# A change to a kernel

A Trainium2 kernel in Tile. Each change is traced through the code before it is run; then its result is given, and at the end why.

## The inputs

From the reference program:

~~~python
D_MODEL = 2048
BATCH = 1
SEQ = 256
DEPTH = 2
HEAD_DIM = 128
MIX_WIDTH = 2048
Q_BLOCK = 128
ROPE_THETA = 10000.0
EPS = 1e-6
MASKED = -1e30
FORCED = 1e9
NSA_HEADS = 8
NSA_KV_GROUPS = 2
NSA_CMP_LEN = 32
NSA_CMP_STRIDE = 16
NSA_CMP_HIDDEN = 256
NSA_SEL_LEN = 64
NSA_SEL_TOPN = 16
NSA_WINDOW = 512
DIFF_HEADS = 4
DIFF_QK_DIM = 64
DIFF_V_DIM = 128
DSA_HEADS = 12
DSA_KV_HEADS = 4
IDX_HEADS = 16
IDX_DIM = 64
DSA_TOPK_MAX = 256
MEM_HEADS = 4
MEM_LEN = 256
EVEN_SPLITS = (
    NSA_HEADS * HEAD_DIM,
    6 * NSA_KV_GROUPS * HEAD_DIM,
    NSA_HEADS * 3,
    NSA_HEADS * HEAD_DIM,
    DIFF_HEADS * 2 * DIFF_QK_DIM,
    DIFF_HEADS * 2 * DIFF_QK_DIM,
    DIFF_HEADS * DIFF_V_DIM,
    DIFF_HEADS * DIFF_V_DIM,
    MEM_HEADS * HEAD_DIM,
    MEM_HEADS * HEAD_DIM,
)
EVEN_IN = sum(EVEN_SPLITS)
ODD_IN = sum(ODD_SPLITS)
N_GROUPS = 4
GROUP_WIDTH = D_MODEL // N_GROUPS
HEAD_DIM_2 = 64
N_HEADS = GROUP_WIDTH // HEAD_DIM_2
RET_CHUNK = 128
HGRN_CHUNK = 32
def setup_inputs(seed=0):
    out = dict(first_inputs(seed))
    for name, value in second_inputs(seed + 1).items():
        if name != "x":
            out[name + "_2"] = value
    return out
def setup_inputs(seed=0):
    import zlib
    import numpy as np
    out = dict(_drawn_inputs(seed))
    spreads = {}
    factors = {'mem_norm_gain': 8.0,
     'mem_qk_gain': 6.76,
     'nsa_qk_gain': 4.892,
     'diff_qk_gain': 2.739,
     'diff_lambda': 3.585,
     'diff_subln_gain': 3.161,
     'dsa_qk_gain': 7.308,
     'mlstm_conv_b_2': 17.848,
     'mlstm_i_bias_2': 8.0,
     'rwkv_k_k_2': 64.0,
     'rwkv_ln_b_2': 13.369,
     'norm_post_mix_2': 2.727,
     'norm_post_ffn_2': 3.017,
     'hgrn_lb_logits_2': 4.503,
     'hgrn_norm_w_2': 4.988,
     'mlstm_norm_w_2': 7.411,
     'rwkv_w_up_2': 4.309,
     'rwkv_k_a_2': 4.41,
     'rwkv_ln_w_2': 5.288}
    for name, (base, spread) in spreads.items():
        noise = np.random.default_rng([zlib.crc32(name.encode()), seed]).standard_normal(out[name].shape)
        drawn = base * np.exp(spread * noise) if base else spread * noise
        out[name] = jnp.asarray(drawn.astype(out[name].dtype))
    for name, factor in factors.items():
        out[name] = (out[name] * factor).astype(out[name].dtype)
    return out
~~~

## The kernel

This version passes the check below. Parts that the changes do not touch are left out, as marked.

~~~python
import math
from contextlib import ExitStack, contextmanager
import numpy as np
import concourse.bacc as bacc
import concourse.bass as bass
import concourse.tile as tile
from concourse import bass_utils, mybir
FT = mybir.dt.float32
FR = mybir.dt.float32r
BF = mybir.dt.bfloat16
I32 = mybir.dt.int32
AF = mybir.ActivationFunctionType
OP = mybir.AluOpType
AX = mybir.AxisListType
PSUM = bass.MemoryType.PSUM
P = 128
T = 256
D = 2048
EPS = 1e-6
BIG = -1e30
def rope_tables(pos, half):
    inv = 10000.0 ** (-np.arange(half, dtype=np.float64) / half)
    ang = pos.astype(np.float64)[:, None] * inv[None, :]
    c, s = np.cos(ang).astype(np.float32), np.sin(ang).astype(np.float32)
    return np.concatenate([c, c], 1), np.concatenate([-s, s], 1)
def by_token(a):
    return np.ascontiguousarray(a.reshape(2, P, -1).transpose(1, 0, 2)).reshape(P, -1)
class Slab:
    def __init__(self):
        self.parts, self.at, self.n = [], {}, 0
    def add(self, name, a):
        a = np.asarray(a)
        if a.shape[0] < P:
            a = np.concatenate([a, np.zeros((P - a.shape[0], a.shape[1]), a.dtype)], 0)
        self.at[name] = (self.n, a.shape[1])
        self.parts.append(a.astype(np.float32, copy=False))
        self.n += a.shape[1]
    def array(self):
        return np.ascontiguousarray(np.concatenate(self.parts, 1))
def const0():
    s = Slab()
    i = np.arange(P)
    s.add("ones", np.ones((P, P)))
    s.add("pair", i[:, None] // 64 == i[None, :] // 64)
    c, sn = rope_tables(np.arange(T), 32)
    s.add("cos64", by_token(c))
    s.add("sin64", by_token(sn))
    for n, v in (("eps", EPS), ("one", 1.0), ("log1024", 10 * math.log(2.0))):
        s.add(n, np.full((P, 1), v))
    return s
# ... lines 51 to 80 left out
def decay_table():
    lg = np.log1p(-np.exp2(-5.0 - np.arange(8, dtype=np.float32))).astype(np.float32)
    rel = np.arange(T)[None, :] - np.arange(P)[:, None]
    d = np.exp(lg[:, None, None] * np.maximum(rel, 0).astype(np.float32)[None]) * (rel >= 0)
    return np.ascontiguousarray(d.transpose(1, 0, 2).astype(np.float32).reshape(P, -1))
SHARED = dict(X=4, xt=8, yt=4, wraw=3, whi=3, wlo=3, rows=3, ss=2, R=1, diag=1, tmp=2, etmp=1, tok=2, y=2, small=14, esmall=12, col=2)
FIRST = dict(g4=10, soft=3, softT=3, mk=2, mv=2, tq=1, k1=3, vc=1, w2=1, grow=1, kcT=1, hT=1, sc=2, gate=2, wi=2,
             pick=2, lam=1, lamv=1)
SECOND = dict(r2=16, g2=12, r1=4, a3=2, vf=2, mx=1, lora=1, nmu=1, mid=4, st=1, rtab=2, gate=3, den=2)
BANKS1 = dict(m=(0, 1, 2, 3), t=(5, 6), e=(4,), x=(5, 6), o=(7,))
BANKS_MIX = dict(m=(0, 1, 2), t=(3, 4), r=(3, 4), x=(5, 6), o=(7,))
BANKS_FFN = dict(m=(0, 1, 2, 3, 4, 5), t=(6, 7), x=(6, 7))
class Later:
    def __init__(self, make):
        self.make, self.made = make, {}
    def __getitem__(self, i):
        if i not in self.made:
            self.made[i] = self.make(i)
        return self.made[i]
def halves(x):
    return [x[:, m] for m in range(2)]
class Emitter:
    def __init__(self, tc, st, a, gains):
        self.tc, self.nc, self.a = tc, tc.nc, a
        self.sp = st.enter_context(tc.tile_pool(name="sp", bufs=1))
        self.ps = st.enter_context(tc.tile_pool(name="ps", bufs=1, space=PSUM))
        self.alias, self.banks = {}, {}
        self.dp = st.enter_context(tc.tile_pool(name="dp", bufs=2, space=bass.MemoryType.DRAM))
        self.at, self.tags = {}, {}
        self.side = iter(())
        self.load_slab(self.sp, "gains", gains)
        w = self.small(1)
        self.nc.vector.memset(w, 0.0)
        self.nc.scalar.activation(w, w, AF.Exp)
    def load_slab(self, pool, name, slab):
        tl = pool.tile([P, slab.n], FT, name=name)
        self.nc.sync.dma_start(tl, self.a[name])
        for k, (o, n) in slab.at.items():
            self.at[k] = tl[:, o : o + n]
    def scope(self, st, name, tags):
        self.lp, self.tags = st.enter_context(self.tc.tile_pool(name=name, bufs=1)), tags
    def c(self, name):
        return self.at[name]
    @contextmanager
    def using(self, **alias):
        old, self.alias = self.alias, {**self.alias, **alias}
        yield
        self.alias = old
    def on_the_way(self):
        return self.using(x="e", tmp="etmp", small="esmall")
    def t(self, shape, tag, dt=FT):
        tag = self.alias.get(tag, tag)
        pool, n = (self.lp, self.tags[tag]) if tag in self.tags else (self.sp, SHARED[tag])
        return pool.tile(shape, dt, tag=tag, bufs=n, name=tag)
    def phase(self, **banks):
        self.banks, self.turn = banks, {k: 0 for k in banks}
    def bank(self, use="x"):
        use = self.alias.get(use, use)
        use = use if use in self.banks else "x"
        b = self.banks[use][self.turn[use] % len(self.banks[use])]
        self.turn[use] += 1
        return self.ps.tile([P, 512], FT, tag=f"b{b}", name=f"b{b}")
    def small(self, n, tag="small"):
        return self.t([P, 16], tag)[:, :n]
    def weights(self, src, j, n):
        nc = self.nc
        raw = self.t([P, 1024], "wraw")[:, : j * n].rearrange("p (j c) -> p j c", j=j)
        hi = self.t([P, 1024], "whi", FR)[:, : j * n].rearrange("p (j c) -> p j c", j=j)
        lo = self.t([P, 1024], "wlo", FR)[:, : j * n].rearrange("p (j c) -> p j c", j=j)
        nc.sync.dma_start(raw, src.rearrange("(j p) c -> p j c", p=P))
        nc.scalar.copy(hi, raw)
        nc.vector.tensor_sub(lo, raw, hi.bitcast(FT))
        return hi, lo
    def mm3(self, out, l, r, start, stop, **kw):
        for i, (x, y) in enumerate(((0, 0), (0, 1), (1, 0))):
            self.nc.tensor.matmul(out, l[x], r[y], start=start and i == 0, stop=stop and i == 2, **kw)
    def by_tokens(self, xg, w, c0, n):
        out = [self.bank("m") for _ in range(2)]
        j = min(16, 1 << int(math.log2(1024 // n)))
        for k in range(0, 16, j):
            wt = self.weights(w[k * P : (k + j) * P, c0 : c0 + n], j, n)
            for i in range(j):
                kt = k + i
                for m in range(2):
                    x = self.x_part(xg, kt, slice(m * P, m * P + P))
                    self.mm3(out[m][:, :n], x, [q[:, i] for q in wt], kt == 0, kt == 15)
            next(self.side, None)
        return [o[:, :n] for o in out]
# ... lines 169 to 182 left out
    def by_channels1(self, xg, w, c0, n):
        out = self.bank("m")[:n, :T]
        wt = None
        j = 8
        for kt in range(16):
            if kt % j == 0:
                wt = self.weights(w[kt * P : (kt + j) * P, c0 : c0 + n], j, n)
            self.mm3(out, [q[:, kt % j] for q in wt], self.x_part(xg, kt), kt == 0, kt == 15)
        return out
    def turned_back(self, xg, w, c0, n):
        p = self.t([P, 512], "tok")[:n, :T]
        self.nc.scalar.copy(p, self.by_channels1(xg, w, c0, n))
        ps = self.bank()
        res = [ps[:, m * P : m * P + n] for m in range(2)]
        self.transposes(res, [p[:, m * P : m * P + P] for m in range(2)])
        return res
    def group_block(self, yg, w, k0, cb):
        ps = [self.bank("m") for _ in range(2)]
        for k in range(0, 4, 2):
            wt = self.weights(w[k0 + k * P : k0 + (k + 2) * P, cb * 512 : cb * 512 + 512], 2, 512)
            for i in range(2):
                for m in range(2):
                    self.mm3(ps[m], [q[:, k + i, m * P : m * P + P] for q in yg],
                             [q[:, i] for q in wt], k + i == 0, k + i == 3)
        return ps
    def out_group(self, yg, w, k0, dst, first):
        for cb in range(4):
            ps = self.group_block(yg, w, k0, cb)
            for m in range(2):
                if first:
                    self.nc.scalar.copy(dst[cb][m], ps[m])
                else:
                    self.nc.vector.tensor_add(dst[cb][m], ps[m], dst[cb][m])
    def pair(self, tag="xt"):
        return [self.t([P, 4, T], tag, FR) for _ in range(2)]
    def split(self, dst, src, scale=None):
        nc = self.nc
        hi, lo = dst
        if scale is None:
            nc.scalar.copy(hi, src)
            nc.vector.tensor_sub(lo, src, hi.bitcast(FT))
        else:
            nc.scalar.activation(hi, src, AF.Identity, scale=scale)
            nc.vector.scalar_tensor_tensor(lo, src, scale, hi.bitcast(FT), OP.mult, OP.subtract)
    def transposes(self, out, srcs):
        for o, s in zip(out, srcs):
            n = s.shape[0]
            self.nc.tensor.transpose(o, s, self.c("ident")[:n, :n])
    def x_pairs(self, X, gain, tag="xt", apart=0):
        pairs = Later(lambda g: self.pair(tag))
        def put(kt, rows, ps):
            self.split([q[:, kt % 4, rows] for q in pairs[kt // 4]], ps, gain[:, kt : kt + 1])
        def one(gm):
            g, m = gm
            ps = self.bank("t").rearrange("p (a b) -> p a b", a=4)
            for i in range(4):
                self.transposes([ps[:, i]], [X[g][m][:, i * P : i * P + P]])
            for i in range(4):
                put(4 * g + i, slice(m * P, m * P + P), ps[:, i])
# ... lines 242 to 258 left out
    def x_part(self, xg, kt, rows=slice(None)):
        g = kt // 4
        if isinstance(xg, Later) and kt % 4 == 0:
            xg[g], xg[min(g + 1, 3)]
        return [q[:, kt % 4, rows] for q in xg[g]]
    def row_scale_of(self, X):
        rows = Later(lambda i: self.row_scale(self.squares(X)))
        return Later(lambda n: rows[0][n])
    def squares(self, X, tag="ss"):
        ss = self.t([P, 2, 4], tag)
        for g in range(4):
            for m in range(2):
                junk = self.t([P, 512], "tmp")
                self.nc.scalar.activation(junk, X[g][m], AF.Square, accum_out=ss[:, m, g : g + 1])
        return ss
    def rsqrt(self, out, v, tmp, by=None):
        nc = self.nc
        y = out.bitcast(I32)
        nc.vector.tensor_scalar(y, v.bitcast(I32), 1, None, OP.logical_shift_right)
        nc.vector.tensor_scalar(y, y, -1, 0x5F3759DF, OP.mult, OP.add)
        nc.vector.tensor_scalar(v, v, -0.5, None, OP.mult)
        for _ in range(3):
            nc.vector.tensor_mul(tmp, out, out)
            nc.vector.tensor_mul(tmp, tmp, v)
            nc.vector.scalar_tensor_tensor(out, tmp, 1.5, out, OP.add, OP.mult)
        if by is not None:
            nc.vector.tensor_scalar(out, out, by, None, OP.mult)
    def row_scale(self, ss):
        nc = self.nc
        st = self.t([P, 7, 2], "rows")
        nc.vector.tensor_reduce(st[:, 5], ss, AX.X, OP.add)
        nc.vector.tensor_scalar(st[:, 5], st[:, 5], 1.0 / D, EPS, OP.mult, OP.add)
        self.rsqrt(st[:, 0], st[:, 5], st[:, 6])
        nc.vector.tensor_scalar(st[:, 1], st[:, 0], -1.0, None, OP.mult)
        nc.vector.tensor_mul(st[:, 2], st[:, 0], st[:, 0])
        nc.vector.tensor_scalar(st[:, 3], st[:, 2], 1.0 / 128, None, OP.mult)
        nc.vector.tensor_scalar(st[:, 4], st[:, 2], 1.0 / 64, None, OP.mult)
        return {n: st[:, i] for i, n in enumerate(("r", "-r", "rr", "rr128", "rr64"))}
    def spread_rows(self, r):
        nc = self.nc
        ps = self.bank()
        for m in range(2):
            d = self.t([P, P], "diag")
            nc.vector.tensor_scalar(d, self.c("ident"), r[:, m : m + 1], None, OP.mult)
            nc.tensor.matmul(ps[:, m * P : m * P + P], self.c("ones"), d, start=True, stop=True)
        R = self.t([P, T], "R")
        nc.scalar.copy(R, ps[:, :T])
        return R
    def head_scale(self, src, nh, dh, rows=None, m=0, n=P, eps=EPS):
        nc = self.nc
        sq = self.t([P, 512], "tmp")[:n, : nh * dh]
        nc.scalar.activation(sq, src, AF.Square)
        f, v, t = (self.small(nh)[:n] for _ in range(3))
        nc.vector.tensor_reduce(v, sq.rearrange("p (h d) -> p h d", h=nh), AX.X, OP.add)
        nc.vector.tensor_scalar(v, v, rows[f"rr{dh}"][:, m : m + 1] if rows else 1.0 / dh, eps, OP.mult, OP.add)
        self.rsqrt(f, v, t, rows["r"][:, m : m + 1] if rows else None)
        return f
    def gain_tables(self, tag, gain, cos, sin, dh, into=None):
        nc = self.nc
        n = cos.shape[1] // dh
        ab = self.t([P, 2, n, dh], tag) if into is None else into
        a, b = ab[:, 0], ab[:, 1]
        c3, s3 = (q.rearrange("p (m d) -> p m d", m=n) for q in (cos, sin))
        for m in range(n):
            nc.vector.tensor_mul(a[:, m], c3[:, m], gain)
            nc.vector.tensor_mul(
                b[:, m].rearrange("p (x y) -> p x y", x=2), s3[:, m].rearrange("p (x y) -> p x y", x=2),
                gain.rearrange("p (x y) -> p x y", x=2)[:, ::-1])
        return a, b
    def rope(self, dst, src, ct, st, nh, dh):
        nc = self.nc
        n = src.shape[0]
        tmp = self.t([P, 512], "tmp")[:n, : nh * dh]
        s3 = src.rearrange("p (h d) -> p h d", h=nh)
        half = dh // 2
        nc.vector.tensor_mul(dst.rearrange("p (h d) -> p h d", h=nh), s3, ct.unsqueeze(1).to_broadcast([n, nh, dh]))
        nc.vector.tensor_mul(
            tmp.rearrange("p (h x d) -> p h x d", h=nh, x=2),
            src.rearrange("p (h x d) -> p h x d", h=nh, x=2)[:, :, ::-1],
            st.rearrange("p (x d) -> p x d", x=2).unsqueeze(1).to_broadcast([n, nh, 2, half]))
        nc.vector.tensor_add(dst, dst, tmp)
    def soft(self, items, nk, fs):
        nc = self.nc
        n = len(items)
        ps = self.bank()[:, : n * nk]
        for i, (l, r, masks) in enumerate(items):
            o = i * nk
            for x, (ml, mr, mc) in enumerate(masks):
                w = mr.shape[1]
                nc.tensor.matmul(ps[:, o + mc : o + mc + w], ml, mr, start=x == 0, stop=False, skip_group_check=True)
            nc.tensor.matmul(ps[:, o : o + nk], l, r, start=not masks, stop=True, skip_group_check=True)
        ps3 = ps.rearrange("p (h k) -> p h k", h=n)
# ... lines 351 to 358 left out
    def turned(self, pt, nk):
        n = pt.shape[1]
        k = nk // P
        ps = self.bank()[:, : n * nk].rearrange("p (h k t) -> p h k t", h=n, k=k)
        for i in range(n):
            for j in range(k):
                self.transposes([ps[:, i, j]], [pt[:, i, j * P : j * P + P]])
        tt = self.t([P, 512], "softT")[:, : n * nk].rearrange("p (h k t) -> p h k t", h=n, k=k)
        self.nc.scalar.copy(tt, ps)
        return tt
    def values(self, out, tt, i, vs):
        k = tt.shape[2]
        for j in range(k):
            self.nc.tensor.matmul(out, tt[:, i, j], vs[j], start=j == 0, stop=j == k - 1)
    def y_turn(self, yg, m, y, scale=None):
        ps = self.bank().rearrange("p (a b) -> p a b", a=4)
        for j in range(4):
            self.transposes([ps[:, j]], [y[:, j * P : j * P + P]])
        if scale is None or scale.shape[1] == 1:
            self.split([q[:, :, m * P : m * P + P] for q in yg], ps, scale)
        else:
            for j in range(4):
                self.split([q[:, j, m * P : m * P + P] for q in yg], ps[:, j], scale[:, j : j + 1])
    def reci(self, src, n, by=None):
        nc = self.nc
        o = self.small(n)
        nc.vector.reciprocal(o, src)
        if by is not None:
            nc.vector.tensor_mul(o, o, by)
        return o
    def load_rows(self, src, tag):
        def make(g):
            x = self.t([P, 2, 512], tag)
            self.nc.sync.dma_start(x, src[:, g * 512 : g * 512 + 512].rearrange("(m p) c -> p m c", p=P))
            return halves(x)
        return Later(make)
    def mem_keys(self):
        nc = self.nc
        M = self.load_rows(self.a["mem"], "X")
        mg = self.x_pairs(M, self.c("gainm"), "g4")
        rows = self.row_scale_of(M)
        res = []
        for l in range(2):
# ... lines 402 to 404 left out
            if l == 0:
# ... lines 406 to 408 left out
                self.identb = self.lp.tile([P, P], BF, name="identb")
                nc.vector.tensor_copy(self.identb, self.c("ident"))
                self.futureb = self.lp.tile([P, P], BF, name="futureb")
# ... lines 412 to 425 left out
    def gate_rows(self, xg, w, c0, rows):
        ps = self.by_tokens(xg, w, c0, 512)
        z = self.t([P, 2, 512], "g4")
        for m in range(2):
            self.nc.scalar.activation(z[:, m], ps[m], AF.Silu, scale=rows["r"][:, m : m + 1])
        return [z[:, m] for m in range(2)]
# ... lines 432 to 435 left out
        ps = self.by_tokens(xg, w, cq, 512)
# ... lines 437 to 445 left out
    def mem_attention(self, proj, kv, yg):
# ... lines 447 to 449 left out
        for m in range(2):
# ... lines 451 to 465 left out
            self.y_turn(yg, m, y)
    def q_roped(self, ps, nh, dh, tabs, rows, m, qT):
        f = self.head_scale(ps, nh, dh, rows, m)
        q = self.t([P, 512], "tok")[:, : nh * dh]
        self.rope(q, ps, tabs[0][:, m], tabs[1][:, m], nh, dh)
        self.block_turn(qT, q, m)
        return f
    def block_turn(self, dst, src, m):
        n = src.shape[1] // P
        b = self.bank()[:, : n * P].rearrange("p (h t) -> p h t", h=n)
        self.transposes([b[:, h] for h in range(n)], [src[:, h * P : h * P + P] for h in range(n)])
        self.nc.scalar.copy(dst[:, :, m * P : m * P + P], b)
    def k_roped(self, ps, nh, dh, tabs, rows, m, kT):
        nc = self.nc
        n = nh * dh
        f = self.head_scale(ps, nh, dh, rows, m)
        kn = self.t([P, 512], "tok")[:, :n]
        nc.vector.tensor_mul(kn.rearrange("p (h d) -> p h d", h=nh), ps.rearrange("p (h d) -> p h d", h=nh),
                             f.unsqueeze(2).to_broadcast([P, nh, dh]))
        k = self.t([P, 512], "tok")[:, :n]
        self.rope(k, kn, tabs[0][:, m], tabs[1][:, m], nh, dh)
        self.block_turn(kT, k, m)
    def blocks(self, ps, j):
# ... lines 489 to 501 left out
    def hidden(self, bps, hp):
        for j, bp in enumerate(bps):
            w1 = self.a["nsa_cmp_w1"][0, j]
            for k in range(0, 32, 4):
                wt = self.weights(w1[k * P : k * P + 512], 4, 256)
                for i in range(4):
                    self.mm3(hp[:30, j], [q[:, k + i] for q in bp], [q[:, i] for q in wt], k + i == 0, k + i == 31,
                             skip_group_check=True)
                yield
# ... lines 511 to 526 left out
    def layer0(self, X, kv):
        nc = self.nc
        w = self.a["even_w_in"][0]
        xg = self.x_pairs(X, self.c("gain0"))
        rows = self.row_scale_of(X)
        self.R = Later(lambda i: self.spread_rows(rows["r"]))
        with self.on_the_way():
# ... lines 534 to 579 left out
            ps = self.turned_back(xg, w, 2560, 24)
            gates = []
            for m in range(2):
                e = self.t([P, 24], "gate")
                nc.scalar.activation(e, ps[m], AF.Exp, scale=rows["-r"][:, m : m + 1])
                nc.vector.tensor_scalar(e, e, 1.0, None, OP.add)
                nc.vector.reciprocal(e, e)
                gates.append(e.rearrange("p (h b) -> p h b", b=3))
            sz = [self.gate_rows(xg, w, 2584 + 512 * gi, rows) for gi in range(2)]
        wo = self.a["w_out"][0]
        yga = [self.pair("yt") for _ in range(2)]
        for gi in range(2):
            for m in range(2):
                self.nsa(gi, m, qT[gi], fs[gi][m], kcT, vc, kT, vs, gates[m][:, 4 * gi : 4 * gi + 4], sz[gi][m],
                         yga[gi])
        with self.on_the_way():
            proj = self.diff_in(xg, w, rows, tdq, tdk)
        for i in range(2):
            self.out_group(yga[i], wo, i * 512, X, False)
        ygd, ygm = self.pair("yt"), self.pair("yt")
        self.diff(proj, ygd)
        with self.on_the_way():
            proj = self.mem_in(0, xg, w, 5656, 6168, rows)
        self.mem_attention(proj, kv, ygm)
        for i, yg in enumerate((ygd, ygm)):
            self.out_group(yg, wo, 1024 + i * 512, X, False)
    def causal(self, m):
        return [(self.identb, self.futureb, m * P)]
# ... lines 608 to 612 left out
        ps = self.bank()[:, :64].rearrange("p (h c) -> p h c", h=4)
# ... lines 614 to 655 left out
        ps = self.by_tokens(xg, w, 3608, 512)
        qT = self.t([P, 4, T], "g4")
        fs = [self.q_roped(ps[m], 8, 64, tq, rows, m, qT) for m in range(2)]
        ps = self.by_tokens(xg, w, 4120, 512)
# ... lines 660 to 662 left out
        ps = self.by_tokens(xg, w, 4632, 512)
# ... lines 664 to 710 left out
    def layer1(self, X, xg, kv):
        nc = self.nc
        w = self.a["odd_w_in"][0]
        rows = self.row_scale_of(X)
# ... lines 715 to 753 left out
        yg = []
        wo = self.a["w_out"][1]
        for c in range(3):
            with self.on_the_way():
# ... lines 758 to 761 left out
            if c == 2:
                self.out_group(yg[0], wo, 0, X, False)
            yp = self.pair("yt")
            for m in range(2):
# ... lines 766 to 785 left out
        with self.on_the_way():
            proj = self.mem_in(1, xg, w, 5200, 5712, rows)
        self.out_group(yg[1], wo, 512, X, False)
        yg.append(self.pair("yt"))
        self.mem_attention(proj, kv, yg[3])
        for i in (2, 3):
            self.out_group(yg[i], wo, i * 512, X, False)
    def pick(self, m, qi, kiT, wi):
        nc = self.nc
        nk = P * (m + 1)
        step = 4 // (m + 1)
        acc = self.t([P, T], "k1")[:, :nk]
        for h0 in range(0, 16, 2 * step):
            for par in range(2):
# ... lines 800 to 807 left out
                for i in range(step):
                    h = h0 + par + 2 * i
                    s = rel[:, i * nk : i * nk + nk]
                    if h == 0:
                        nc.vector.tensor_scalar(acc, s, wi[:, h : h + 1], None, OP.mult)
                    else:
                        nc.vector.scalar_tensor_tensor(acc, s, wi[:, h : h + 1], acc, OP.mult, OP.add)
        last = acc[:, m * P : m * P + P]
        nc.vector.tensor_add(last, last, self.c("future"))
        for _ in range(8):
            mx = self.small(8)
            nc.vector.max(mx, acc)
            nc.vector.match_replace(acc, mx, acc, -3e38)
        nb = self.t([P, T], "pick", BF)[:, :nk]
        nc.vector.tensor_scalar(nb, acc, -2e38, BIG, OP.is_gt, OP.mult)
        last = nb[:, m * P : m * P + P]
        nc.vector.tensor_add(last, last, self.c("future"))
        return nb
    def rows_out(self, ps):
        p = self.t([P, 2, T], "tok")
        self.nc.vector.tensor_mul(p, ps, self.R[0].unsqueeze(1).to_broadcast([P, 2, T]))
        return p
    def pair_sums(self, src, n):
        res = []
        for b in range(0, n, 2):
            ps = self.bank().rearrange("p (a t) -> p a t", a=2)
            for i in range(min(2, n - b)):
                self.nc.tensor.matmul(ps[:, i], self.c("pair"), src[:, b + i], start=True, stop=True)
            res.append(ps)
        return res
    def by_tokens1(self, xg, w, c0, n):
        out = self.bank("m")[:, : 2 * n].rearrange("p (m c) -> p m c", m=2)
        j = min(16, 1 << int(math.log2(1024 // n)))
        for k in range(0, 16, j):
            wt = self.weights(w[k * P : (k + j) * P, c0 : c0 + n], j, n)
            for i in range(j):
                kt = k + i
                for m in range(2):
                    x = self.x_part(xg, kt, slice(m * P, m * P + P))
                    self.mm3(out[:, m], x, [q[:, i] for q in wt], kt == 0 and m == 0, kt == 15,
                             skip_group_check=True)
        return out
    def scaled_rows(self, ps, rows, func):
        v = self.t([P, 2, T], "g2")
        for m in range(2):
            self.nc.scalar.activation(v[:, m], ps[:, m], func, scale=rows["r"][:, m : m + 1])
        return v
    def turned_rows(self, dst, y):
        b = self.bank().rearrange("p (i t) -> p i t", i=2)
        for m in range(2):
            self.transposes([b[:, i, m * P : m * P + P] for i in range(2)],
                            [y[:, (2 * m + i) * P : (2 * m + i + 1) * P] for i in range(2)])
        dst(b)
    def retention(self, hf, xg, w, rows, tabs, yg):
        nc = self.nc
        qk = []
        for x in range(2):
            ps = self.by_tokens1(xg, w, 512 * x + 256 * hf, 256)
            q = self.t([P, 512], "tok")
            tt = self.t([P, 2, T], "g2")
            with self.using(x="m", tmp="etmp"):
                for m in range(2):
                    self.rope(q[:, m * T : m * T + T], ps[:, m], tabs[m][:, 2 * x], tabs[m][:, 2 * x + 1], 4, 64)
                self.turned_rows(lambda b: nc.scalar.copy(tt, b), q)
            qk.append(tt)
        qT, kT = qk
        v = self.scaled_rows(self.by_tokens1(xg, w, 1024 + 256 * hf, 256), rows, AF.Identity)
        sz = self.scaled_rows(self.by_tokens1(xg, w, 1536 + 256 * hf, 256), rows, AF.Silu)
        o = self.bank("o").rearrange("p (m c) -> p m c", m=2)
        for h in range(4):
            r = slice(64 * (h % 2), 64 * (h % 2) + 64)
            if h % 2 == 0:
                dec = self.t([P, 2, T], "g2")
                h0 = 4 * hf + h
                nc.sync.dma_start(dec, self.a["decay"][:, h0 * T : h0 * T + 2 * T].rearrange("p (h t) -> p h t", h=2))
            ps = self.bank()
            nc.tensor.matmul(ps[:, :T], kT[r, h // 2, :P], qT[r, h // 2], start=True, stop=True)
            nc.tensor.matmul(ps[:, T : T + P], kT[r, h // 2, P:], qT[r, h // 2, P:], start=True, stop=True)
            a = self.t([P, 384], "a3")
            nc.vector.tensor_mul(a[:, :T], ps[:, :T], dec[:, h % 2])
            nc.vector.tensor_mul(a[:, T:], ps[:, T : T + P], dec[:, h % 2, :P])
            self.head_out(o, a, h, v)
        of = o.rearrange("p m c -> p (m c)")
        f = self.head_scale(of, 8, 64)
        y = self.t([P, 512], "y")
        y3 = y.rearrange("p (h d) -> p h d", h=8)
        nc.vector.tensor_mul(y3, of.rearrange("p (h d) -> p h d", h=8), f.unsqueeze(2).to_broadcast([P, 8, 64]))
        nc.vector.tensor_mul(y, y, sz.rearrange("p m c -> p (m c)"))
        self.turned_rows(lambda b: self.split([q[:, 2 * hf : 2 * hf + 2] for q in yg], b), y)
    def head_out(self, o, a, h, v):
        c = slice(h * 64, h * 64 + 64)
        mm = self.nc.tensor.matmul
        mm(o[:, 0, c], a[:, :P], v[:, 0, c], start=True, stop=True)
        mm(o[:, 1, c], a[:, P:T], v[:, 0, c], start=True, stop=False)
        mm(o[:, 1, c], a[:, T : T + P], v[:, 1, c], start=False, stop=True)
    def hgrn(self, l, hf, xg, w, yg):
        nc = self.nc
        g2 = lambda: self.t([P, 2, T], "g2")
# ... lines 906 to 942 left out
        nc.tensor.matmul(o.rearrange("p a t -> p (a t)"), self.c("ident"), dg.rearrange("p a t -> p (a t)"),
                         start=True, stop=False, skip_group_check=True)
        for h in (128, 64, 32, 16, 8, 4, 2, 1):
            nb = T // (2 * h)
# ... lines 947 to 977 left out
            for par in range(2):
                r = slice(64 * par, 64 * par + 64)
                for i in range(2):
                    out = o[r, i].rearrange("p (b j k) -> p b j k", j=2, k=h)[:, :, 1]
                    nc.tensor.matmul(out, vc[:, i * P + 64 * par : i * P + 64 * par + 64], am[:, par, i],
                                     start=False, stop=h == 1, skip_group_check=True)
        sq = g2()
        nc.scalar.activation(sq, o, AF.Square)
# ... lines 986 to 994 left out
    def mlstm_gates(self, l, xg, w, rows):
        nc = self.nc
        g = self.t([P, T], "y")[:16]
        nc.vector.tensor_mul(g, self.by_channels1(xg, w, 6144, 16), self.R[0][:16])
        gt = self.bank()[:8]
        for i in range(2):
            nc.tensor.matmul(gt[:, i * T : i * T + T], self.c("ident")[:16, 8 * i : 8 * i + 8], g,
                             start=True, stop=True)
        G = [self.t([P, 512], "g2")[:8] for _ in range(2)]
        ai, F, x, M = (G[i // 2][:, i % 2 * T : i % 2 * T + T] for i in range(4))
        nc.vector.tensor_scalar(x, gt[:, T : 2 * T], self.c(f"fb{l}")[:8], None, OP.add)
        nc.scalar.activation(M, x, AF.Abs)
        nc.scalar.activation(M, M, AF.Exp, scale=-1.0)
        nc.scalar.activation(M, M, AF.Ln, bias=self.c("one")[:8])
        nc.vector.scalar_tensor_tensor(x, x, 0.0, M, OP.min, OP.subtract)
        for m in range(2):
            t = slice(m * P, m * P + P)
            nc.vector.tensor_tensor_scan(F[:, t], self.c("ones")[:8], x[:, t], F[:, P - 1 : P] if m else 0.0,
                                         OP.mult, OP.add)
        nc.vector.scalar_tensor_tensor(ai, gt[:, :T], self.c(f"ib{l}")[:8], F, OP.add, OP.subtract)
        MX = self.t([P, 384], "mx")[:8]
        nc.vector.tensor_tensor_scan(MX[:, :T], ai, ai, 0.0, OP.max, OP.max)
        nc.vector.tensor_copy(MX[:, T:], MX[:, P:T])
        nc.vector.tensor_add(x, F, MX[:, :T])
        nc.scalar.activation(x, x, AF.Exp, scale=-1.0)
        b = self.bank()[:, :64].rearrange("p (a m h) -> p a m h", a=2, m=2)[:, :, :, :8]
        for m in range(2):
            t = slice(m * P, m * P + P)
            self.transposes([b[:, 0, m], b[:, 1, m]], [ai[:, t], x[:, t]])
        at = self.t([P, 2, 2, 8], "gate")
        nc.vector.tensor_copy(at, b)
        return MX, at
    def mlstm(self, l, hf, xg, w, rows, gates, yg):
        nc = self.nc
        MX, at = gates
        cw, cb = self.c(f"convw{l}"), self.c(f"convb{l}")
        qk = []
# ... lines 1032 to 1049 left out
        for h in range(4):
# ... lines 1051 to 1054 left out
            for c0 in (0, T):
                nc.tensor.matmul(pd[:, c0 : c0 + P], self.identb, self.laterb, start=c0 == 0, stop=False,
                                 skip_group_check=True)
            nc.tensor.matmul(pd[:, :384], sel, MX, start=False, stop=True, skip_group_check=True)
            dm = self.t([P, 384], "a3")
            for m, cc in ((0, slice(0, T)), (1, slice(T, 384))):
# ... lines 1061 to 1068 left out
            nc.tensor.matmul(db[:, 0:1], dm[:, :P], one, start=True, stop=True)
            nc.tensor.matmul(db[:, 1:2], dm[:, P:T], one, start=True, stop=False)
            nc.tensor.matmul(db[:, 1:2], dm[:, T:], one, start=False, stop=True)
            nc.vector.tensor_copy(den[:, :, h], db)
        nc.scalar.activation(den, den, AF.Abs)
# ... lines 1074 to 1082 left out
        def out(b):
            for i in range(2):
                kt = 2 * hf + i
                self.split([q[:, kt] for q in yg], b[:, i], self.c(f"mlw{l}")[:, kt : kt + 1])
        self.turned_rows(out, y)
    def shifted(self, ps, dst, mu, one_mu):
        nc = self.nc
        p = self.rows_out(ps)
        for i in range(2):
            m, n = mu[:, i : i + 1], one_mu[:, i : i + 1]
            nc.vector.tensor_scalar(dst[:, i], p[:, i], n, None, OP.mult)
            nc.vector.scalar_tensor_tensor(dst[:, i, 1:], p[:, i, : T - 1], m, dst[:, i, 1:], OP.mult, OP.add)
# ... lines 1095 to 1139 left out
        for hf in range(2):
# ... lines 1141 to 1161 left out
    def rwkv_half(self, l, hf, r, k, v, sg, a, g, kk, t1, bv, nka, yg):
        nc = self.nc
        LAM = 0.6065306597126334
# ... lines 1165 to 1206 left out
        kb = g2()
        b = self.bank().rearrange("p (x a c) -> p x a c", x=2, a=2)
        for x, src in enumerate((k, a)):
            self.transposes([b[:, x, i] for i in range(2)], [src[:, i, :P] for i in range(2)])
        nc.scalar.copy(kb, b.rearrange("p x a c -> p x (a c)"))
        heads = [(par, i, slice(64 * par, 64 * par + 64), i * P + 64 * par) for par in range(2) for i in range(2)]
        S = None
        for m in range(2):
            t = slice(m * P, m * P + P)
            grams = []
            for src in (a, k):
                gm = [self.t([P, 4, P], "r2") for _ in range(2)]
                for par in range(2):
                    ps = self.bank().rearrange("p (a x t) -> p a x t", a=2, x=2)
                    for i in range(2):
                        q = heads[2 * par + i][2]
                        mm(ps[:, i, 0], src[q, i, t], kk[q, i, t], start=True, stop=True)
                        mm(ps[:, i, 1], src[q, i, t], r[q, i, t], start=True, stop=True)
                    for x, n in enumerate(("past", "now")):
                        nc.vector.tensor_mul(gm[x][:, 2 * par : 2 * par + 2], ps[:, :, x],
                                             self.c(n).unsqueeze(1).to_broadcast([P, 2, P]))
                grams.append(gm)
            gb, gk = grams
            it, inv = (self.t([P, 4, P], "r2") for _ in range(2))
            nc.vector.tensor_mul(it, gb[0], self.c("nstep").unsqueeze(1).to_broadcast([P, 4, P]))
            nc.vector.tensor_add(it, it, self.c("ident").unsqueeze(1).to_broadcast([P, 4, P]))
            b = self.bank().rearrange("p (h t) -> p h t", h=4)
            self.transposes([b[:, h] for h in range(4)], [it[:, h] for h in range(4)])
            nc.scalar.copy(inv, b)
            for h in (2, 4, 8, 16, 32):
                left = lambda x: x.rearrange("p (b j k) -> p b j k", j=2, k=h)[:, :, 0]
                ps = self.bank()[:, :T].rearrange("p (h c) -> p h c", h=4)
                for i in range(4):
                    mm(ps[:, i].rearrange("p (b k) -> p b k", k=h), gb[0][:, i], left(inv[:, i]), start=True, stop=True)
                pl = self.t([P, T], "r1").rearrange("p (h c) -> p h c", h=4)
                nc.vector.tensor_mul(pl, ps, self.c(f"low{h}").unsqueeze(1).to_broadcast([P, 4, 64]))
                ps = self.bank()[:, :T].rearrange("p (h c) -> p h c", h=4)
                for i in range(4):
                    mm(ps[:, i], it[:, i], pl[:, i], start=True, stop=True)
                lv = inv.rearrange("p h (b j k) -> p (h b) j k", j=2, k=h)[:, :, 0]
                nc.vector.tensor_sub(lv, lv, ps.rearrange("p h (b k) -> p (h b) k", k=h))
                b = self.bank().rearrange("p (h t) -> p h t", h=4)
                self.transposes([b[:, i] for i in range(4)], [inv[:, i] for i in range(4)])
                nc.scalar.copy(it, b)
            u = self.t([P, T], "r1").rearrange("p (h c) -> p h c", h=4)
            for par in range(2):
                ps = self.bank()[:, :P].rearrange("p (i c) -> p i c", i=2)
                for i in range(2):
                    h = 2 * par + i
                    _, _, q, c = heads[h]
                    if S is not None:
                        mm(ps[:, i], kk[q, i, t], S[q, i], start=True, stop=False)
                    mm(ps[:, i], gk[0][:, h], vt[:, m, c : c + 64], start=S is None, stop=True)
                nc.scalar.copy(u[:, 2 * par : 2 * par + 2], ps)
            ps = self.bank()[:, :T].rearrange("p (h c) -> p h c", h=4)
            for h in range(4):
                mm(ps[:, h], it[:, h], u[:, h], start=True, stop=True)
            nu = self.t([P, T], "r1").rearrange("p (h c) -> p h c", h=4)
            nc.vector.tensor_scalar(nu, ps, -1.0, None, OP.mult)
            lu = self.t([P, T], "r1").rearrange("p (h c) -> p h c", h=4)
            for out, x, w in ((lu, nu[:64], lambda h: gb[0][:64, h, 64:]), (nu, lu[64:], lambda h: it[64:, h, 64:])):
                ps = self.bank()[:, :T].rearrange("p (h c) -> p h c", h=4)
                for h in range(4):
                    mm(ps[64:, h], w(h), x[:, h], start=True, stop=True)
                if out is lu:
                    nc.scalar.copy(lu[64:], ps[64:])
                else:
                    nc.vector.tensor_sub(nu[64:], nu[64:], ps[64:])
            y = self.t([P, T], "r1").rearrange("p (i j c) -> p i j c", i=2, j=2)
            for par in range(2):
                ps = self.bank()[:, :P].rearrange("p (i c) -> p i c", i=2)
                for i in range(2):
                    h = 2 * par + i
                    _, _, q, c = heads[h]
                    if S is not None:
                        mm(ps[:, i], r[q, i, t], S[q, i], start=True, stop=False)
                    mm(ps[:, i], gk[1][:, h], vt[:, m, c : c + 64], start=S is None, stop=False)
                    mm(ps[:, i], gb[1][:, h], nu[:, h], start=False, stop=True)
                nc.scalar.copy(y[:, :, par], ps)
            if m == 0:
                ps = self.bank()[:, :P].rearrange("p (i c) -> p i c", i=2)
                for h in range(4):
                    _, i, q, c = heads[h]
                    mm(ps[q, i], kb[:, 0, c : c + 64], vt[:, 0, c : c + 64], start=True, stop=False)
                    mm(ps[q, i], kb[:, 1, c : c + 64], nu[:, h], start=False, stop=True)
                S = self.t([P, 2, 64], "st")
                for i in range(2):
                    nc.vector.tensor_scalar(S[:, i], ps[:, i], dec[:, i : i + 1], None, OP.mult)
            y = y.rearrange("p i j c -> p (i j) c")
            mean, var, f, tmp = (self.small(4) for _ in range(4))
            bc = lambda x: x.unsqueeze(2).to_broadcast([P, 4, 64])
            nc.vector.tensor_reduce(mean, y, AX.X, OP.add)
            nc.vector.tensor_scalar(mean, mean, 1.0 / 64, None, OP.mult)
            nc.vector.tensor_sub(y, y, bc(mean))
            sq = self.t([P, T], "r1").rearrange("p (h c) -> p h c", h=4)
            nc.scalar.activation(sq, y, AF.Square)
            nc.vector.tensor_reduce(var, sq, AX.X, OP.add)
            nc.vector.tensor_scalar(var, var, 1.0 / 64, 64e-5, OP.mult, OP.add)
            self.rsqrt(f, var, tmp)
            nc.vector.tensor_mul(y, y, bc(f))
            b = self.bank()[:, :T].rearrange("p (i t) -> p i t", i=2)
            yf = y.rearrange("p h c -> p (h c)")
            self.transposes([b[:, i] for i in range(2)], [yf[:, i * P : i * P + P] for i in range(2)])
            z = self.t([P, T], "r1").rearrange("p (i t) -> p i t", i=2)
            for i in range(2):
                nc.scalar.activation(z[:, i], b[:, i], AF.Identity, scale=col("lnw", i), bias=col("lnb", i))
            nc.vector.tensor_add(z, z, bv[:, :, t])
            nc.vector.tensor_mul(z, z, g[:, :, t])
            self.split([q[:, 2 * hf : 2 * hf + 2, t] for q in yg], z)
    def last_group(self, yg, w, k0, acc, gain):
        nc = self.nc
        ss = [self.t([P, 4], "ss") for _ in range(2)]
        def take(cb, m, ps, pg):
            x = acc[cb][m]
            nc.vector.tensor_add(x, ps, x)
            junk = self.t([P, 512], "tmp")
            nc.scalar.activation(junk, x, AF.Square, accum_out=ss[m][:, cb : cb + 1])
            if cb < 3:
                nc.vector.tensor_mul(x, x, pg)
        def gains(cb):
            pg = self.t([P, 512], "y")
            nc.sync.dma_start(pg, gain[cb * 512 : cb * 512 + 512].partition_broadcast(P))
            return pg
        for cb in range(2):
            ps, pg = self.group_block(yg, w, k0, cb), gains(cb)
            for m in range(2):
                take(cb, m, ps[m], pg)
        with self.using(whi="xt", wlo="xt"):
            wts = [[self.weights(w[k0 + k * P : k0 + (k + 2) * P, cb * 512 : cb * 512 + 512], 2, 512)
                    for k in (0, 2)] for cb in (2, 3)]
        pgs = [gains(cb) for cb in (2, 3)]
        r = []
        for m in range(2):
            for cb in (2, 3):
                ps = self.bank("m")
                for k in range(4):
                    self.mm3(ps, [q[:, k, m * P : m * P + P] for q in yg],
                             [q[:, k % 2] for q in wts[cb - 2][k // 2]], k == 0, k == 3)
                take(cb, m, ps, pgs[cb - 2])
            v, t, f = (self.small(1) for _ in range(3))
            nc.vector.tensor_reduce(v, ss[m], AX.X, OP.add)
            nc.vector.tensor_scalar(v, v, 1.0 / D, EPS, OP.mult, OP.add)
            self.rsqrt(f, v, t)
            r.append(f)
        return pgs[1], r
    def add_scaled(self, dst, acc, pg, r, old):
        def make(g, m):
            if g == 3:
                self.nc.vector.tensor_mul(acc[g][m], acc[g][m], pg)
            self.nc.vector.scalar_tensor_tensor(dst[g][m], acc[g][m], r[m], old[g][m], OP.mult, OP.add)
            return dst[g][m]
        return [Later(lambda m, g=g: make(g, m)) for g in range(4)]
    def mixing(self, l, X):
        nc = self.nc
        w = self.a["w_in_2"][l]
        self.phase(**BANKS_MIX)
        keep = self.dp.tile([4, P, 2, 512], FT, name="keep")
        xg = self.x_pairs(X, self.c(f"premix{l}"))
        rows = self.row_scale_of(X)
        self.R = Later(lambda i: self.spread_rows(rows["r"]))
        def table(m):
            tb = self.t([P, 4, 64], "rtab")
            for i, (n, f) in enumerate((("cos64", 1.0), ("sin64", 1.0), ("cos64", 0.125), ("sin64", 0.125))):
                nc.vector.tensor_scalar(tb[:, i], self.c(n)[:, m * 64 : m * 64 + 64], rows["r"][:, m : m + 1], f,
                                        OP.mult, OP.mult)
            return tb
        tabs = Later(table)
        ys = [self.pair("yt") for _ in range(4)]
        with self.using(x="r", small="esmall"):
            self.rwkv(l, X, keep, xg, w, ys[3])
        for hf in range(2):
            self.retention(hf, xg, w, rows, tabs, ys[0])
        for hf in range(2):
            self.hgrn(l, hf, xg, w, ys[1])
        gates = self.mlstm_gates(l, xg, w, rows)
        for hf in range(2):
            self.mlstm(l, hf, xg, w, rows, gates, ys[2])
        acc = [halves(self.t([P, 2, 512], "X")) for _ in range(4)]
        wo = self.a["w_out_2"][l]
        for i, g in enumerate((3, 0, 1)):
            self.out_group(ys[g], wo, g * 512, acc, i == 0)
        def old(g, m):
            x = self.t([P, 512], "g2")
            nc.vector.tensor_copy(x[:, :1], acc[3][1][:, :1])
            nc.sync.dma_start(x, keep[g, :, m])
            return x
        olds = [[old(g, m) for m in range(2)] for g in range(4)]
        pg, r = self.last_group(ys[2], wo, 1024, acc, self.a["norm_post_mix_2"][l])
        return self.add_scaled(acc, acc, pg, r, olds)
    def ffn(self, l, X):
        nc = self.nc
        self.phase(**BANKS_FFN)
        wg, wu, wd = (self.a[f"w_ffn_{n}_2"][l] for n in ("gate", "up", "down"))
        xg = self.x_pairs(X, self.c(f"preffn{l}"), apart=2)
        rows = self.row_scale_of(X)
        acc = [[self.t([P, 512], "r2") for _ in range(2)] for _ in range(4)]
        last = None
        for g in range(11):
            ps = self.by_tokens(xg, wg, g * 512, 512)
            s = [self.t([P, 512], "g2") for _ in range(2)]
            for m in range(2):
                nc.scalar.activation(s[m], ps[m], AF.Silu, scale=rows["r"][:, m : m + 1])
            ps = self.by_tokens(xg, wu, g * 512, 512)
            for m in range(2):
                nc.vector.scalar_tensor_tensor(s[m], ps[m], rows["r"][:, m : m + 1], s[m], OP.mult, OP.mult)
            if last is not None:
                self.out_group(last, wd, (g - 1) * 512, acc, g == 1)
            last = self.pair("yt")
            for m in range(2):
                self.y_turn(last, m, s[m])
        pg, r = self.last_group(last, wd, 10 * 512, acc, self.a["norm_post_ffn_2"][l])
        return self.add_scaled(X, acc, pg, r, X)
def cols(v):
    return np.ascontiguousarray(np.asarray(v).reshape(-1, P).T)
def rep(v):
    return np.broadcast_to(np.asarray(v).reshape(1, -1), (P, np.asarray(v).size))
def gain_slab(a):
    s = Slab()
    s.add("ident", np.eye(P))
    s.add("gainm", cols(a["mem_norm_gain"]))
    for l in range(2):
        s.add(f"gain{l}", cols(a["norm_gain"][l]))
        s.add(f"premix{l}", cols(a["norm_pre_mix_2"][l]))
        s.add(f"preffn{l}", cols(a["norm_pre_ffn_2"][l]))
    return s
def param_slab(a):
    s = Slab()
    for l in range(2):
        s.add(f"memq{l}", cols(a["mem_qk_gain"][l, 0]))
        s.add(f"memk{l}", cols(a["mem_qk_gain"][l, 1]))
        s.add(f"dsaq{l}", rep(a["dsa_qk_gain"][0, l]))
        s.add(f"diffq{l}", rep(a["diff_qk_gain"][0, l]))
        s.add(f"cpos{l}", np.asarray(a["nsa_cmp_pos"])[0, l].T)
    for l in range(4):
        s.add(f"nsaq{l}", rep(a["nsa_qk_gain"][0, l]))
    s.add("lam", rep(a["diff_lambda"][0]))
    s.add("subln", cols(a["diff_subln_gain"][0]))
    return s
def param2(a):
    s = Slab()
    f = lambda n, l: np.asarray(a[n + "_2"])[l]
    for l in range(2):
        for n, k in (("hgrnw", "hgrn_norm_w"),
                     ("mlw", "mlstm_norm_w"), ("mu", "rwkv_mu"), ("w0", "rwkv_w0"), ("a0", "rwkv_a0"),
                     ("kk", "rwkv_k_k"), ("ka", "rwkv_k_a"), ("rk", "rwkv_r_k"), ("lnw", "rwkv_ln_w"),
                     ("lnb", "rwkv_ln_b"), ("convb", "mlstm_conv_b"), ("hlog", "hgrn_lb_logits")):
            s.add(n + str(l), cols(f(k, l)))
        s.add(f"convw{l}", f("mlstm_conv_w", l).reshape(4, 8, P).transpose(2, 1, 0).reshape(P, 32))
        s.add(f"ib{l}", f("mlstm_i_bias", l)[:, None])
        s.add(f"fb{l}", f("mlstm_f_bias", l)[:, None])
    s.add("v01", cols(f("rwkv_v0", 0)))
    return s
def lora_arrays(a):
    res = []
    for l in range(2):
        f = lambda n: np.asarray(a[n + "_2"])
        wa = np.concatenate([f("rwkv_w_up")[l], f("rwkv_a_up")[l]], 0)
        vd = f("rwkv_v_down")[0].reshape(4, P, 32).transpose(1, 0, 2).reshape(P, P)
        res.append(np.concatenate([wa, f("rwkv_g_up")[l], vd], 1))
    return np.ascontiguousarray(np.stack(res))
def block1(e):
    with ExitStack() as st:
        e.phase(**BANKS1)
        e.scope(st, "first", FIRST)
        kv = e.mem_keys()
        X = e.load_rows(e.a["x"], "X")
        e.layer0(X, kv[0])
        e.layer1(X, e.x_pairs(X, e.c("gain1")), kv[1])
    return X
def block2(e, X):
    nc = e.nc
    with ExitStack() as st:
        e.scope(st, "second", SECOND)
        e.load_slab(e.lp, "consts2", const2())
        e.load_slab(e.lp, "params2", e.params[1])
        e.identb = e.lp.tile([P, P], BF, name="identb2")
        nc.vector.tensor_copy(e.identb, e.c("ident"))
        e.laterb = e.lp.tile([P, P], BF, name="laterb")
        nc.vector.tensor_copy(e.laterb, e.c("later"))
        lb = e.lp.tile([P, 12], FT, name="lb")
        l0, l1, mx = e.c("hlog0"), e.c("hlog1"), lb[:, 8:]
        nc.vector.tensor_max(mx, l0, l1)
        nc.vector.tensor_sub(lb[:, :4], l1, mx)
        nc.vector.tensor_sub(lb[:, 4:8], l0, mx)
        nc.scalar.activation(lb[:, :8], lb[:, :8], AF.Exp)
        nc.vector.tensor_add(mx, lb[:, :4], lb[:, 4:8])
        nc.vector.reciprocal(mx, mx)
        nc.vector.tensor_mul(lb[:, :4], lb[:, :4], mx)
        nc.vector.tensor_mul(lb[:, 4:8], lb[:, 4:8], mx)
        e.at["lb"] = lb
        for l in range(2):
            X = e.mixing(l, X)
            X = e.ffn(l, X)
    return X
WEIGHTS = ("mem_w_kv", "w_out", "even_w_in", "nsa_cmp_w1", "nsa_cmp_w2", "odd_w_in", "w_in_2", "w_out_2",
           "w_ffn_gate_2", "w_ffn_up_2", "w_ffn_down_2", "norm_post_mix_2", "norm_post_ffn_2")
def kernel(**inputs):
    a = {k: np.asarray(v) for k, v in inputs.items()}
    params, gains = [param_slab(a), param2(a)], gain_slab(a)
    arrays = {k: a[k] for k in WEIGHTS}
    arrays.update(x=a["x"][0], mem=a["mem"][0], lora=lora_arrays(a), v_up=a["rwkv_v_up_2"][0], decay=decay_table(),
                  gains=gains.array(), consts0=const0().array(), consts1=const1().array(), consts2=const2().array(),
                  params1=params[0].array(), params2=params[1].array())
    nc = bacc.Bacc("TRN2", target_bir_lowering=False, num_devices=1)
    aps = {k: nc.dram_tensor(f"in_{k}_dram", v.shape, mybir.dt.from_np(v.dtype), kind="ExternalInput").ap()
           for k, v in arrays.items()}
    out = nc.dram_tensor("out_0_dram", (T, D), FT, kind="ExternalOutput").ap()
    with tile.TileContext(nc) as tc, ExitStack() as st:
        e = Emitter(tc, st, aps, gains)
        e.params = params
        X = block1(e)
        X = block2(e, X)
        for g in range(4):
            for m in range(2):
                nc.sync.dma_start(out[m * P : m * P + P, g * 512 : g * 512 + 512], X[g][m])
    res = bass_utils.run_bass_kernel_spmd(
        nc, [{f"in_{k}_dram": np.ascontiguousarray(v) for k, v in arrays.items()}], core_ids=[0])
    return res.results[0]["out_0_dram"].reshape(1, T, D)
~~~

## The check

Each version is built for the chip and then run in the instruction-level simulator with its race detector on. The run must end, and the outputs must be finite and agree with the reference within bounds. A version can fail by a data race, a semaphore race, a deadlock, NaN or inf, wrong values, a read of memory that it has not written, or a refusal by the build. The simulator fills memory that was never written with NaN and refuses most reads of bytes that still belong to an earlier tile. Tile gives a tile its slot at its first write; tiles of one tag take their slots in the order in which the code first writes them, while other ready work may be reordered; a deadlock over slots is found when the kernel is built.

## Change 1, to the kernel above

~~~diff
--- before.py
+++ after.py
@@ -1375,15 +1375,15 @@
         with self.using(x="r", small="esmall"):
             self.rwkv(l, X, keep, xg, w, ys[3])
         for hf in range(2):
+            self.hgrn(l, hf, xg, w, ys[1])
+        for hf in range(2):
             self.retention(hf, xg, w, rows, tabs, ys[0])
-        for hf in range(2):
-            self.hgrn(l, hf, xg, w, ys[1])
         gates = self.mlstm_gates(l, xg, w, rows)
         for hf in range(2):
             self.mlstm(l, hf, xg, w, rows, gates, ys[2])
         acc = [halves(self.t([P, 2, 512], "X")) for _ in range(4)]
         wo = self.a["w_out_2"][l]
-        for i, g in enumerate((3, 0, 1)):
+        for i, g in enumerate((3, 1, 0)):
             self.out_group(ys[g], wo, g * 512, acc, i == 0)
         def old(g, m):
             x = self.t([P, 512], "g2")
~~~

### Trace

1. Hunk, first part: `self.hgrn(l, hf, xg, w, ys[1])` for both halves now runs before `self.retention(..., ys[0])`. The tags touched are `yt`, `g2`, `y`, `tok`, `a3` and `rtab`, plus the m banks 0, 1, 2, the x banks 5, 6 and bank 7. Second part: the `out_group` order becomes 3, 1, 0, so ys[1] is consumed before ys[0]. No shape or weight offset changes.

2. Does any value depend on the order? `hgrn` fills ys[1] and `retention` fills ys[0], and neither printed call takes the other's result. `wo, g * 512` keeps each group's rows of the output weight. `i == 0` still falls on g = 3, so acc is first written by the copy. Only the order of the fp32 sums moves. Values close.

3. Are the tables for retention still produced? `tabs = Later(table)` makes them on first use, from `rows` and the constants. Moving that use later leaves writer before reader. Closed by `self.made[i] = self.make(i)`.

4. How many slots serve ys? `ys = [self.pair("yt") for _ in range(4)]` names 8 tiles, while `yt=4` in SHARED and SECOND has no `yt`. Each pair takes two tiles, so two pairs are live at once. Slots come at first write. ys[3] takes two in `rwkv`. Before the change ys[0] takes the other two, and ys[1] waits for ys[3]. After it, ys[1] takes them and ys[0] becomes the third pair. The last printed reader of ys[3] is `self.out_group(ys[3], wo, 1536, acc, True)`, which stands after both `mlstm` calls in the code. So retention's first split must wait until that out_group has been pulled ahead. Can it be?

5. Retention hf = 0, by hand. The q and k turns run under `using(x="m")`, on m banks. Heads 0 to 3 take x banks alternately, and bank 7 collects o. `y` is then written and `turned_rows` takes one more x bank, call it A (5 or 6). Its consumer is `self.split([q[:, 2 * hf : 2 * hf + 2] for q in yg], b)`, which reads PSUM directly and writes ys[0]. With no `yt` slot free the split cannot run, so bank A stays held.

6. Retention hf = 1. `by_tokens1` for q, k, v and gate goes through the m banks into `g2` tiles, needing no x bank. Head 0 takes the other x bank and its two `tensor_mul` release it. Head 1 executes `ps = self.bank()`, whose rotation names A again. A is held by hf = 0, so heads 1 to 3 do not run, o is incomplete, and `y = self.t([P, 512], "y")` of hf = 1 is never written.

7. Can later work pass around this? `mlstm_gates` begins with `g = self.t([P, T], "y")[:16]`. Tag `y` has two slots, but its tiles are first written in code order, and hf = 1's y comes earlier. So g waits. Its source `self.by_channels1(xg, w, 6144, 16)` sits in an m bank, call it B, whose only reader is the multiply that writes g. B stays held.

8. Does out_group(ys[3]) reach its end without B? `group_block` takes `[self.bank("m") for _ in range(2)]` for each of four cb, 8 takes over three banks in rotation. Any three consecutive takes include B. Thus even if `mlstm` took no m bank at all, a matmul of this out_group would need B by its third take. The unprinted part of `mlstm` can only put more takes and weight tiles in front. So ys[3] is not released.

9. The cycle: ys[0]'s first write needs ys[3]'s slots; these need out_group(ys[3]); that needs bank B; B needs the write of g in tag `y`; that follows hf = 1's y; that needs x bank A; A needs the split into ys[0]. Every link is a slot or a first-write order, so reordering ready work cannot open it.

10. Does the former order avoid the same ring? There ys[0] found slots at once, so both retention halves drained A and wrote `y`. The third pair was ys[1], written at the end of `hgrn`, whose tail is left out; no claim is made on its lines. The pair waiting last, ys[2], has bank-reading splits in `mlstm`, but `mlstm_gates` is already past, so its m bank is no longer held. The ring in step 9 belongs to the new order.

11. Is the new 3, 1, 0 itself at fault? It would release ys[3], then ys[1] for ys[2], matching the slot sequence. That part closes; it is never reached.

12. Forecast: values and operands are unaffected, and no race was found on the printed lines. The slot cycle is met on every schedule and is found when the kernel is built, so a deadlock comes first.

Verdict before the run: it deadlocks (chance of passing: 6 in 100).

### Result

The version deadlocked.

~~~text
DeadlockException: Deadlock detected!
Tile yt_9151 (needed by I-13309, InstTensorCopy from kernel.py::222) is waiting for a slot of tag 'yt' (without tag= or offset=, a tile's tag is its name) of pool 'sp' (bufs=4); all of that tag's slots are held by yt_9153, yt_9154, yt_9157, yt_9158.
Tile b5_13845 (needed by I-13846, InstMatmult from kernel.py::884) is waiting for a slot of tag 'b5' (without tag= or offset=, a tile's tag is its name) of pool 'ps' (bufs=1); all of that tag's slots are held by b5_13304.
Tile b0_14257 (needed by I-14264, InstMatmult from kernel.py::156) is waiting for a slot of tag 'b0' (without tag= or offset=, a tile's tag is its name) of pool 'ps' (bufs=1); all of that tag's slots are held by b0_13904.
Tile whi_14349 (needed by I-14352, InstTensorCopy from kernel.py::151) is waiting for a slot of tag 'whi' (without tag= or offset=, a tile's tag is its name) of pool 'sp' (bufs=3); all of that tag's slots are held by whi_14259, whi_14289, whi_14319.
Tile wraw_14442 (needed by I-14445, InstDMACopy from kernel.py::150) is waiting for a slot of tag 'wraw' (without tag= or offset=, a tile's tag is its name) of pool 'sp' (bufs=3); all of that tag's slots are held by wraw_14348, wraw_14382, wraw_14412.
If the tiles on a line above must be live at the same time, raise bufs= for their tag or give some of them another tag.
  line 1514, in kernel: with tile.TileContext(nc) as tc, ExitStack() as st:
~~~

## Trying a fix

Step 9 found it: yt_9151 (ys[0]) waits behind ys[1] and ys[3], held as yt_9153, 9154, 9157 and 9158; its waiting split keeps b5_13304, blocking b5_13845. Held b0_13904 blocks b0_14257. The repair must consume ys[3] before retention; whi and wraw only queue behind.

~~~diff
--- before.py
+++ after.py
@@ -1377,13 +1377,14 @@
         for hf in range(2):
             self.hgrn(l, hf, xg, w, ys[1])
+        acc = [halves(self.t([P, 2, 512], "X")) for _ in range(4)]
+        wo = self.a["w_out_2"][l]
+        self.out_group(ys[3], wo, 3 * 512, acc, True)
         for hf in range(2):
             self.retention(hf, xg, w, rows, tabs, ys[0])
+        self.out_group(ys[1], wo, 512, acc, False)
         gates = self.mlstm_gates(l, xg, w, rows)
         for hf in range(2):
             self.mlstm(l, hf, xg, w, rows, gates, ys[2])
-        acc = [halves(self.t([P, 2, 512], "X")) for _ in range(4)]
-        wo = self.a["w_out_2"][l]
-        for i, g in enumerate((3, 1, 0)):
-            self.out_group(ys[g], wo, g * 512, acc, i == 0)
+        self.out_group(ys[0], wo, 0, acc, False)
         def old(g, m):
             x = self.t([P, 512], "g2")
~~~

In code order ys[3] is now consumed before ys[0] is written and ys[1] before ys[2], so four yt slots suffice without pulling work ahead. The sum order 3, 1, 0 stays, and no tag grows. The new risk is acc taking all four X slots earlier: it assumes that the left-out part of rwkv has already saved X to keep and that mlstm needs no X tile, both likely. Chance of passing: 88 in 100.

The patched version passed the check.

The run confirms that taking `out_group(ys[3], ...)` before `retention` breaks the ring; the patched version was not run on a chip. It cures the fault and keeps both orders that the change set. The three output calls no longer stand together after `mlstm`. The try's "must" is too strict: the message itself offers more slots for the tag, and by the printed code a place after `retention` but ahead of `mlstm_gates` would also put the call before the held m bank; neither was run. Whether `out_group(ys[1], ...)` also had to move was not tested alone. That `X` is free for `acc` so early was a guess at left-out lines, marked likely; the pass agrees with it.

## Why change 1 failed

The deciding rule comes from the check's description: a tile takes its slot at its first write, and tiles of one tag are first written in code order, so other ready work cannot open a ring of such waits. In the passing kernel `ys[0]` found free slots, so both halves of `retention` drained their banks and wrote `y`; the pair that waited first began in `hgrn`, whose tail is left out.

On a chip. The build stops while the instructions are being ordered, so no program exists and nothing reaches a chip.

The trace in hindsight. The forecast was right, and by the real cause. Steps 4 to 9 decided it and hold, but for one clause of step 6. Step 1's list of tags leaves out `tmp`, `etmp`, `small` and the weight tags `wraw`, `whi` and `wlo`, which `retention` also uses. Step 6 says that heads 1 to 3 do not run, but head 2's two score matmuls use the x bank that head 0 released and may run; its `a` must still wait behind head 1's in tag `a3`, so o stays incomplete all the same. That the held m bank of the message is the one of step 7 is only likely. Step 10 stays partly open, since the writes of `hgrn` are not printed. Step 11's order 3, 1, 0 passed in the patched version, but with its calls spread out; the loop after `mlstm` was never tried without the ring.

To carry over. When calls that share a tag with too few slots are reordered, find which call now makes the first write that must wait, which PSUM bank its source holds meanwhile, and whether the call that frees the slots lies behind code needing that bank or a later tile of a blocked tag.
